# A change to a kernel

A Trainium2 kernel in Tile. Each change is traced through the code before it is run; then its result is given, and at the end why.

## The inputs

From the reference program:

~~~python
D_MODEL = 1024
BATCH = 1
SEQ = 1024
DEPTH = 1
DEC_BATCH = 8
DEC_SEQ = 4
PAST_LEN = 4096
PAGE_SIZE = 128
N_HEADS_A = 8
N_KV_A = 2
HD_A = 64
GROUP_A = N_HEADS_A // N_KV_A
WINDOW = 128
BLOCK = WINDOW
ROPE_THETA = 500000.0
ROPE_DIM = HD_A // 4
N_HEADS_R = 4
DK_R = 128
DV_R = 256
RET_CHUNK = 128
RET_THETA = 10000.0
D_FF = 3 * D_MODEL
CONV_W = 3
EPS = 1e-6
NEG_INF = -1e30
Q_A = N_HEADS_A * HD_A
KV_A = N_KV_A * HD_A
QK_R = N_HEADS_R * DK_R
V_R = N_HEADS_R * DV_R
D_IN = Q_A + 2 * KV_A + 2 * QK_R + 2 * V_R + 2 * D_MODEL
kernel_name = 'hybrid_swa_sink_retention_convffn_step'
_drawn_inputs = setup_inputs
def setup_inputs(seed: int = 0) -> dict:
    key = jax.random.key(seed)
    ks = jax.random.split(key, 20)
    F2 = 2 * D_FF
    def nrm(k, shape, scale):
        return jax.random.normal(k, shape, jnp.float32) * scale
    return {
        'x_prompt': nrm(ks[0], (BATCH, SEQ, D_MODEL), 1.0),
        'x_sample': nrm(ks[1], (DEC_BATCH, DEC_SEQ, D_MODEL), 1.0),
        'cache_k': nrm(ks[2], (DEPTH, DEC_BATCH, WINDOW, N_KV_A, HD_A), 1.0),
        'cache_v': nrm(ks[3], (DEPTH, DEC_BATCH, WINDOW, N_KV_A, HD_A), 1.0),
        'state_ret': nrm(ks[4], (DEPTH, DEC_BATCH, N_HEADS_R, DK_R, DV_R), 0.3),
        'state_conv': nrm(ks[5], (DEPTH, DEC_BATCH, CONV_W - 1, F2), 1.0),
        'w_in': nrm(ks[6], (DEPTH, D_MODEL, D_IN), D_MODEL ** -0.5),
        'attn_sinks': nrm(ks[7], (DEPTH, N_HEADS_A), 0.5),
        'w_a_proj': nrm(ks[8], (DEPTH, Q_A, D_MODEL), Q_A ** -0.5),
        'w_r_proj': nrm(ks[9], (DEPTH, V_R, D_MODEL), V_R ** -0.5),
        'w_o': nrm(ks[10], (DEPTH, D_MODEL, D_MODEL), D_MODEL ** -0.5),
        'g_pre_mix': 1.0 + nrm(ks[11], (DEPTH, D_MODEL), 0.05),
        'g_post_mix': 1.0 + nrm(ks[12], (DEPTH, D_MODEL), 0.05),
        'g_pre_ffn': 1.0 + nrm(ks[13], (DEPTH, D_MODEL), 0.05),
        'g_post_ffn': 1.0 + nrm(ks[14], (DEPTH, D_MODEL), 0.05),
        'w_up': nrm(ks[15], (DEPTH, D_MODEL, F2), D_MODEL ** -0.5),
        'conv_w': nrm(ks[16], (DEPTH, CONV_W, F2), CONV_W ** -0.5),
        'conv_b': nrm(ks[17], (DEPTH, F2), 0.01),
        'w_down': nrm(ks[18], (DEPTH, D_FF, D_MODEL), D_FF ** -0.5),
    }
def setup_inputs(seed=0):
    import zlib
    import numpy as np
    out = dict(_drawn_inputs(seed))
    spreads = {}
    factors = {'attn_sinks': 22.64, 'conv_b': 6.899}
    for name, (base, spread) in spreads.items():
        noise = np.random.default_rng([zlib.crc32(name.encode()), seed]).standard_normal(out[name].shape)
        drawn = base * np.exp(spread * noise) if base else spread * noise
        out[name] = __import__('jax').numpy.asarray(drawn.astype(out[name].dtype))
    for name, factor in factors.items():
        out[name] = (out[name] * factor).astype(out[name].dtype)
    return out
~~~

## The kernel

This version passes the check below. Parts that the changes do not touch are left out, as marked.

~~~python
import itertools
import numpy as np
from contextlib import ExitStack
import concourse.bass as bass
import concourse.tile as tile
from concourse import mybir
from concourse.masks import make_identity
F32 = mybir.dt.float32
F32R = mybir.dt.float32r
U32 = mybir.dt.uint32
AF = mybir.ActivationFunctionType
ALU = mybir.AluOpType
AX = mybir.AxisListType
PSUM = bass.MemoryType.PSUM
DRAM = bass.MemoryType.DRAM
P = 128
D = 1024
KD = D // P
SEQ = 1024
NB = 8
DB, DS = 8, 4
NS = DB * DS
T = NS + SEQ
SMP = 8
CHUNKS = [(0, 288), (288, 384), (672, 384)]
CTILES = [(8, 0, 1), (2, 3, 4), (5, 6, 7)]
LCHUNKS = [(0, 416), (416, 384), (800, 256)]
LTILES = [(8, 0, 1, 2), (3, 4, 5), (6, 7)]
PAST = 4096
DFF = 3072
F2 = 2 * DFF
NPAIR = DFF // P
SLICE = 4
EPS = 1e-6
NEG = -1e30
Q0, K0, V0, QR0, KR0, VR0, GR0, GA0, GM0 = (
    0, 512, 640, 768, 1280, 1792, 2816, 3840, 4864)
GAMMA = [1.0 - 2.0 ** (-5 - h) for h in range(4)]
DK_SCALE = 128.0 ** -0.5
def rows(tt):
    return NS if tt == SMP else P
def cols(tt):
    return slice(0, NS) if tt == SMP else slice(NS + P * tt, NS + P * tt + P)
def constants():
    f = np.float32
    pos = np.concatenate([np.tile(PAST + np.arange(DS), DB), np.arange(SEQ)]).astype(f)
# ... lines 47 to 55 left out
    rcos, rsin = np.cos(th).astype(f), np.sin(th).astype(f)
# ... lines 57 to 88 left out
A_SHUF = [i + 8 if i < 8 else (i - 8 if i < 16 else i) for i in range(32)]
R_SHUF = [i ^ 1 for i in range(32)]
NPRE = 3
N_T = 16
NGR = 3
NG1 = 3
NLAST = 2
A11, A12, A22, S1, S2, S3, S4 = range(7)
PORD = (A11, A12, S2, S3, A22, S1, S4)
HW = T // 4
ROWS_A22 = [(0, NS), (NS, P), (NS + P, HW - NS - P), (2 * HW + 8, P), (2 * HW + 8 + P, P)]
ROWS_S4 = [(HW, P), (HW + P, P), (2 * HW - 8, 16)]
LASTP = [(0, 136, [(3 * HW, 8), (3 * HW + 8, P)]), (136, 128, [(3 * HW + 136, P)])]
NU = 6 * DB
UW = NU + 2 + SEQ
def trunk(ctx, tc, I, O):
    nc = tc.nc
    mult, add, sub = ALU.mult, ALU.add, ALU.subtract
    V, S, G, TE = nc.vector, nc.scalar, nc.gpsimd, nc.tensor
    ld, st = nc.sync, nc.gpsimd
    def pool(name, bufs=1, stack=None, side="right", **kw):
        if stack is not None:
            kw.update(side=side, reuse_waits="tile")
        return (stack or ctx).enter_context(tc.tile_pool(name=name, bufs=bufs, **kw))
    w_in, w_up, w_down = I["w_in"][0], I["w_up"][0], I["w_down"][0]
# ... lines 114 to 116 left out
    gm_d = dram.tile([2 * KD, P, T], F32, name="gm_d")
    a_d = dram.tile([KD, P, T], F32, name="a_d")
    z_d = dram.tile([4, P, 7, 2, HW], F32, name="z_d")
    r_d = dram.tile([4, 1, P, KD, 2 * P], F32, name="r_d")
    new_d = dram.tile([2, NS, P], F32, name="new_d")
    x2_d = dram.tile([NB + 1, P, D], F32, name="x2_d")
    h_d = dram.tile([NPAIR, P, T], F32, name="h_d")
    t_d = dram.tile([NPAIR // 2, P, 4, 2, HW], F32, name="t_d")
    s_d = dram.tile([4, 3, P, KD, 2 * P], F32, name="s_d")
    cst = pool("cst")
    sml = pool("sml", 4)
    wraw = pool("wraw", 2)
    wsp = pool("wsp", 3)
    x_stack, t_stack, ps_stack, tr_stack, at_stack = (ExitStack() for _ in range(5))
    xpool = pool("xpool", stack=x_stack, side="left")
    tpool = pool("tpool", N_T, stack=t_stack, side="left")
    def ppool(name, bufs, stack):
        return pool(name, bufs, stack=stack, side="left", space=PSUM)
    pmm = ppool("pmm", 2, ps_stack)
    pa = ppool("pa", 3, ps_stack)
    pb = ppool("pb", 2, ps_stack)
    pc1 = ppool("pc1", 1, ps_stack)
    def TT(name, shape=(P, T), dt=F32):
        return tpool.tile(list(shape), dt, name=name, tag="T")
    gt_stack, rt_stack, ph_stack = ExitStack(), ExitStack(), ExitStack()
    gpool = pool("gpool", 2, stack=gt_stack)
    rpool = pool("rpool", 3, stack=rt_stack)
    def RT(name):
        return rpool.tile([P, 384], F32, name=name, tag="rope")
    def GT(name):
        return gpool.tile([P, 384], F32, name=name, tag="stage")
    def pin(ins):
        tc.keep_in_program_order(ins)
    PIN = [False]
    def pinned(ins):
        if PIN[0]:
            pin(ins)
    def psum(pl, tag, dt=F32):
        return pl.tile([P, 512], dt, name="ps_" + tag, tag=tag)
    def ps_mm():
        return psum(pmm, "mm")
    def ps_a(dt=F32):
        return psum(pa, "a", dt)
    def ps_b(dt=F32):
        return psum(pb, "b", dt)
    def ps_c(dt=F32):
        return psum(pc1, "c", dt)
    def ps_8(j=0):
        return psum(p8, "mt"[j])
    def ps_t():
        return ps_8(1)
    ident = cst.tile([P, P], F32, name="ident")
    make_identity(nc, ident)
    mhalf = cst.tile([P, 16], F32, name="mhalf")
    G.memset(mhalf, -0.5)
    X = (xpool.tile([P, KD, T], F32R, name="xh"), xpool.tile([P, KD, T], F32R, name="xl"))
    def f32(ap):
        return ap.bitcast(F32)
    def ew(eng, out, in0, in1, op):
        if eng is V:
            pinned(V.scalar_tensor_tensor(out=out, in0=in0, scalar=1.0, in1=in1, op0=mult, op1=op))
        else:
            eng.tensor_tensor(out=out, in0=in0, in1=in1, op=op)
    def split(hi, lo, src, eng=None):
        pinned(S.copy(out=hi, in_=src))
        ew(eng or V, lo, src, f32(hi), sub)
    def weights(k, n, parts, where=None, eng=None, later=None):
        raw = wraw.tile([P, k, n], F32, name="w_raw", tag="raw")
        for dst, src in parts:
            ld.dma_start(out=dst(raw), in_=src)
        if where is not None:
            tag = {"tag": "T"} if where is tpool else {"bufs": 2}
            hi = where.tile([P, k, n], F32R, name="w_hiT", **tag)
            lo = where.tile([P, k, n], F32R, name="w_loT", **tag)
        else:
            hi = wsp.tile([P, k, n], F32R, name="w_hi", tag="hi")
            lo = wsp.tile([P, k, n], F32R, name="w_lo", tag="lo")
# ... lines 194 to 199 left out
        return hi, lo
    def wcols(w, c0, n, r0=0, k=KD, **kw):
        src = w[r0:r0 + k * P, c0:c0 + n].rearrange("(k p) n -> p k n", p=P)
        return weights(k, n, [(lambda r: r, src)], **kw)
    def mm3(ps, wh, wl, xh, xl, start, stop, **kw):
        TE.matmul(ps, wh, xh, start=start, stop=False, **kw)
        TE.matmul(ps, wh, xl, start=False, stop=False, **kw)
        TE.matmul(ps, wl, xh, start=False, stop=stop, **kw)
    def sample_cols(t):
        for i in range(2):
            G.tensor_copy(out=t[:, :, NS * i:NS * i + NS], in_=X[i][:, :, 0:NS])
    def halves_of(t):
        return t.rearrange("p (j x c) -> p j x c", j=2, x=2)
    def actX(k, c0, n):
        return X[0][:, k, c0:c0 + n], X[1][:, k, c0:c0 + n]
    def gemm_chunk(w, act, c0, n, nk=KD, n0=0, ps=None):
        wh, wl = w
        ps = ps_mm() if ps is None else ps
        for k in range(nk):
            xh, xl = act(k, c0, n)
            mm3(ps[:, :n], wh[:, k, n0:n0 + P], wl[:, k, n0:n0 + P], xh, xl, k == 0, k == nk - 1)
        return ps[:, :n]
    def gemm(w, act, evac, nk=KD, n0=0):
        for ci, (c0, n) in enumerate(CHUNKS):
            evac(ci, c0, n, gemm_chunk(w, act, c0, n, nk, n0))
    def rsqrt_mean(ss, n, r, c):
        ms = sml.tile([P, 16], F32, name="ms")
        pinned(V.tensor_scalar(out=ms[:r, :c], in0=ss, scalar1=1.0 / n, scalar2=EPS, op0=mult, op1=add))
        rs = sml.tile([P, 16], F32, name="rs")
        G.tensor_tensor(out=rs[:r, :c], in0=ms[:r, :c], in1=mhalf[:r, :c], op=ALU.pow)
        return rs[:r, :c]
    def quad_sums(w, d, m, pt, kk, q):
        q = q[:, :, :2 * P]
        for u in range(2):
            r0, c0 = 1024 * pt + 512 * kk, (m + 4 * u) * P
            pin(ld.dma_start(out=q[:, :, u * P:u * P + P],
                             in_=w[r0:r0 + 512, c0:c0 + P].rearrange("(k p) n -> p k n", p=P)))
        a11, a12, a21, a22 = (q[:, r::2, u * P:u * P + P] for u in range(2) for r in range(2))
        ew(V, a22, a21, a22, add)
        ew(V, a21, a11, a21, sub)
        ew(V, a11, a22, a11, sub)
        ew(V, a12, a12, a11, sub)
        st.dma_start(out=d[m, pt, :, 4 * kk:4 * kk + 4], in_=q)
    def down_sums(n, q):
        quad_sums(w_down, s_d, n // 6, n // 2 % 3, n % 2, q)
    def quad_weights(raw, w, d, p, c, pt):
# ... lines 246 to 254 left out
        hi = wsp.tile([P, KD, P], F32R, name="w_hi", tag="hi")
        lo = wsp.tile([P, KD, P], F32R, name="w_lo", tag="lo")
        split(hi, lo, raw)
        return hi, lo
    def load_x(dst, tt):
        return ld.dma_start(out=dst, in_=xs_in if tt == SMP else xp[tt * P:(tt + 1) * P, :])
    def to_X(src, tt, psf, qs=None):
        n, c = rows(tt), cols(tt)
        per = min(KD, 512 // n)
        for q in range(KD // per) if qs is None else qs:
            ps = psf()
            for k in range(per):
                TE.transpose(ps[:, k * n:(k + 1) * n],
                             src[:, (per * q + k) * P:(per * q + k + 1) * P], ident[:n, :n])
            v = ps[:, :per * n].rearrange("p (k t) -> p k t", k=per)
            split(X[0][:, per * q:per * q + per, c], X[1][:, per * q:per * q + per, c], v)
    def bcast(vec, name):
        t = TT(name, (P, D))
        ld.dma_start(out=t, in_=vec.partition_broadcast(P))
        return t
    def rope(ps, c0, n, mask, cosT, sinT, out):
        sh = RT("sh")
        V.stream_shuffle(sh[:, :n], ps, mask)
        t1 = RT("t1") if out is None else out
        V.tensor_tensor(out=t1[:, :n], in0=ps, in1=cosT[:, c0:c0 + n], op=mult)
        V.tensor_tensor(out=sh[:, :n], in0=sh[:, :n], in1=sinT[:, c0:c0 + n], op=mult)
        V.tensor_tensor(out=t1[:, :n], in0=t1[:, :n], in1=sh[:, :n], op=add)
        return t1[:, :n]
    def norm_load(tt):
        xt = (TT("xt", (P, D)) if tt in (SMP, 0, 1) else p0.tile([P, D], F32, name="xt", bufs=2))[:rows(tt)]
        pin(load_x(xt, tt))
        return xt
    def norm_square(xt):
        n = xt.shape[0]
        xn = p0.tile([P, D], F32, name="xn", bufs=3)[:n]
        ss = sml.tile([P, 1], F32, name="ss")[:n]
        pinned(S.activation(xn, xt, AF.Square, accum_out=ss))
        return xn, ss
    def norm_scale(xn, xt, r, g, n=slice(0, D)):
        pinned(V.scalar_tensor_tensor(out=xn[:, n], in0=xt[:, n], scalar=r, in1=g, op0=mult, op1=mult))
    def norm_in(tt, xt=None):
        n = rows(tt)
        xt = norm_load(tt) if xt is None else xt
        xn, ss = norm_square(xt)
        norm_scale(xn, xt, rsqrt_mean(ss, D, n, 1), g_pre[:n])
        PIN[0] = False
        to_X(xn, tt, ps_a)
    attp = pool("attp", 1, stack=at_stack)
    p0 = pool("p0", 1, stack=ph_stack)
    g_row = p0.tile([1, D], F32, name="g_row")
    one = p0.tile([1, P], F32, name="one")
    V.memset(one, 1.0)
    x8 = norm_load(SMP)
    pin(ld.dma_start(out=g_row, in_=I["g_pre_mix"][0].partition_broadcast(1)))
    x0, x1 = norm_load(0), norm_load(1)
    g_pre = p0.tile([P, D], F32, name="g_pre")
# ... lines 311 to 314 left out
    kv8 = attp.tile([P, 2, 2, P], F32, name="kv8")
    kT8 = attp.tile([P, NS], F32, name="kT8")
    qs8 = attp.tile([P, 2, 4, NS], F32, name="qs8")
    G.memset(qs8, 0.0)
    halves = (slice(0, 64), slice(64, 128))
    def ev_k(ci, c0, n, ps):
        t = rope(ps, c0, n, A_SHUF, acos, asin, None)
        for v in range(2):
# ... lines 323 to 327 left out
        if ci != 1:
# ... lines 329 to 333 left out
            S.copy(out=kv8[:, 0, 1 - ci // 2, :], in_=ps2[:, :P])
    def ev_v(ci, c0, n, ps):
        t = RT("vT")[:, :n]
        S.copy(out=t, in_=ps)
# ... lines 338 to 352 left out
    def q_weights(j, **kw):
        def src(c0):
            return w_in[:, c0:c0 + 64].rearrange("(k p) n -> p k n", p=P)
        return weights(KD, P, [(lambda r: r[:, :, 0:64], src(64 * j)),
                               (lambda r: r[:, :, 64:128], src(256 + 64 * j))], **kw)
    def ev_q(j):
        def ev(ci, c0, n, ps):
            t = rope(ps, c0, n, A_SHUF, acos, asin, None)
            for v in range(2):
                a, b = halves[v], halves[1 - v]
                q = qS[j][v]
                S.activation(q[a, c0:c0 + n], t[a], AF.Copy, scale=0.125)
                V.scalar_tensor_tensor(out=q[b, c0:c0 + n], in0=t[a], scalar=0.125,
                                       in1=f32(q[a, c0:c0 + n]), op0=mult, op1=sub)
                if ci == 0:
                    S.activation(qs8[a, v, j, :], t[a, 0:NS], AF.Copy, scale=0.125)
        return ev
    def ev_gm(m):
        def ev(ci, c0, n, ps):
            t = GT("gstage")[:, :n]
            S.copy(out=t, in_=ps)
            st.dma_start(out=gm_d[m, :, c0:c0 + n], in_=t)
        return ev
    kS = [[TT("kS%d%d" % (s, v), dt=F32R) for v in range(2)] for s in range(2)]
    vS = [TT("vS%d" % v, (P, NB, P), F32R) for v in range(2)]
    qS = [[TT("qS%d%d" % (j, v), dt=F32R) for v in range(2)] for j in range(2)]
# ... lines 379 to 384 left out
    for t, nm in ((acos, "acos"), (asin, "asin")):
        for b in (0, 64):
            ld.dma_start(out=t[b:b + 16], in_=I[nm])
    PIN[0] = True
    hs = (slice(0, 512), slice(512, D))
    def gain(hf):
        pin(S.copy(out=g_pre[:, hs[hf]], in_=gps[hf]))
    xn8, ss8 = norm_square(x8)
    r8 = rsqrt_mean(ss8, D, NS, 1)
# ... lines 394 to 412 left out
    for tt in CTILES[1]:
        norm_in(tt)
    units.append((q_weights(0, eng=G), ev_q(0)))
    units.append((q_weights(1, where=tpool, eng=G), ev_q(1)))
    for ci, (c0, n) in enumerate(CHUNKS):
        for tt in CTILES[2] if ci == 1 else ():
            norm_in(tt)
        for w, ev in units:
            ev(ci, c0, n, gemm_chunk(w, actX, c0, n))
    ph_stack.close()
    ap = pool("ap", 1, stack=ph_stack)
    def AT(name, shape, dt=F32, **kw):
        return ap.tile(list(shape), dt, name=name, **kw)
    up = AT("up", (P, 2, P), U32)
    tri = AT("tri", (P, 1, P))
    dS = [AT("dS%d" % v, (P, NB - 1, P), F32R) for v in range(2)]
    dv = AT("dv", (P, NB - 1, P), tag="ph", bufs=2)
    V.tensor_tensor(out=dv, in0=vraw[:, 1:], in1=vraw[:, :NB - 1], op=sub)
    for v in range(2):
        a, b = halves[v], halves[1 - v]
        split(dS[v][:, :, a], dS[v][:, :, b], dv[:, :, a])
    negt = AT("negt", (P, 1, 1))
    ld.dma_start(out=up, in_=I["up"])
    ld.dma_start(out=tri, in_=I["tri"])
    G.memset(negt, NEG)
    sink = AT("sink", (P, 8))
    sinkc = AT("sinkc", (P, 2))
    sinks = I["attn_sinks"][0]
    ld.dma_start(out=sink, in_=sinks.partition_broadcast(P))
    for g in range(4):
        G.tensor_copy(out=sinkc[32 * g:32 * g + 32, :], in_=sink[32 * g:32 * g + 32, g::4])
    for s, nm in enumerate("kv"):
        st.dma_start(out=O[nm + "_prompt"][0, 0].rearrange("r k d -> r (k d)"), in_=kv8[:, s, 0, :])
        dst = O[nm + "_sample"][0].rearrange("b r k d -> b r (k d)")
        st.dma_start(out=new_d[s], in_=kv8[:NS, s, 1, :])
        st.dma_start(out=dst[:, P - DS:P, :], in_=new_d[s].rearrange("(b t) c -> b t c", t=DS))
    def attn_pair(jp, blk):
        c = cols(blk)
        comb = AT("comb", (P, 4, P + 1), bufs=2)
        G.tensor_copy(out=comb[:, :, P:].rearrange("p (v j) o -> p v (j o)", v=2),
                      in_=sink.rearrange("p (v a j) -> p a v j", v=2, a=2)[:, jp])
        for v in range(2):
            ps = ps_a().rearrange("p (j s) -> p j s", j=2)
            kc = slice(c.start - P, c.stop) if blk else slice(c.start, c.stop + P)
            for jj in range(2):
                q = qS[2 * jp + jj][v][:, c]
                for s in range(2):
                    TE.matmul(ps[:, jj, :], q, kS[s][v][:, kc], start=s == 0, stop=s == 1)
            cj = comb[:, 2 * v:2 * v + 2, :P]
            cur = ps[:, :, P:] if blk else ps[:, :, :P]
            S.copy(out=cj, in_=cur)
            V.copy_predicated(out=cj, mask=up, data=ps[:, :, :P] if blk else negt.broadcast_to([P, 2, P]))
        negm = sml.tile([P, 4], F32, name="negm")
        V.tensor_reduce(out=negm, in_=comb, axis=AX.X, op=ALU.max, negate=True)
        den = sml.tile([P, 4], F32, name="den")
        for h in range(4):
            S.activation(comb[:, h, :], comb[:, h, :], AF.Exp, bias=negm[:, h:h + 1],
                         accum_out=den[:, h:h + 1])
        V.reciprocal(out=den, in_=den)
        for h in range(4):
            S.mul(comb[:, h, :P], comb[:, h, :P], den[:, h:h + 1])
        pt = ps_b()
        for h in range(4):
            TE.transpose(pt[:, h * P:(h + 1) * P], comb[:, h, :P], ident)
        ph = AT("ph", (P, 2, 4, P), F32R, bufs=2)
        split(ph[:, 0], ph[:, 1], pt.rearrange("p (h q) -> p h q", h=4))
        if blk:
            pc = AT("pc", (P, 2, 4, P), F32R, bufs=2)
            for s in range(2):
                V.tensor_tensor(out=pc[:, s], in0=f32(ph[:, s]), in1=tri.broadcast_to([P, 4, P]), op=mult)
        po = ps_c().rearrange("p (v g q) -> p v g q", v=2, g=2)
        tmp = AT("pvt", (P, 2, P))
        for v in range(2):
            ops = [(vS[v][:, blk - 1, :], ph), (dS[v][:, blk - 1, :], pc)] if blk else [(vS[v][:, 0, :], ph)]
            for i, (w, pr) in enumerate(ops):
                for s in range(2):
                    TE.matmul(po[:, v], w, pr[:, s, 2 * v:2 * v + 2, :],
                              start=i == 0 and s == 0, stop=i == len(ops) - 1 and s == 1)
            a, b = halves[v], halves[1 - v]
            S.copy(out=tmp[a], in_=po[b, v])
            V.tensor_tensor(out=tmp[a], in0=po[a, v], in1=tmp[a], op=add)
        for jj in range(2):
            split(qS[2 * jp + jj][0][:, c], qS[2 * jp + jj][1][:, c], tmp[:, jj])
    for j in range(2, 4):
        qS.append([TT("qS%d%d" % (j, v), dt=F32R) for v in range(2)])
    for blk in range(NB):
        attn_pair(0, blk)
    for m in range(NG1):
        gemm(wcols(w_in, GA0 + m * P, P), actX, ev_gm(m))
    for j in (2, 3):
        gemm(q_weights(j), actX, ev_q(j))
    for blk in range(NB):
        attn_pair(1, blk)
    for m in range(NG1, 4):
        gemm(wcols(w_in, GA0 + m * P, P), actX, ev_gm(m))
    smask, cvt, ckT = TT("smask"), TT("cvt", (P, DB, P)), TT("ckT", (P, DB * P))
    ld.dma_start(out=smask, in_=I["smask"])
    ld.dma_start(out=cvt, in_=I["cache_v"][0].rearrange("b r k d -> r b (k d)"))
    ld.dma_start(out=ckT, in_=I["ckT"])
    o8 = AT("o8", (P, P), tag="o8")
    pT9 = AT("pT9", (P, P), tag="pvt")
    G.memset(pT9, 0.0)
    for v in range(2):
        sc = TT("sc", (P, T + 1))
        lq = qs8[:, v].rearrange("p g t -> p (g t)")
        for c0, n, rhs in ((0, 512, ckT[:, 0:512]), (512, 512, ckT[:, 512:]), (SEQ, NS, kT8)):
            ps = ps_a()
            TE.matmul(ps[:, :n], lq, rhs, start=True, stop=True)
            V.tensor_tensor(out=sc[:, c0:c0 + n], in0=ps[:, :n], in1=smask[:, c0:c0 + n], op=add)
        G.tensor_copy(out=sc[:, T:], in_=sinkc[:, v:v + 1])
        negm = sml.tile([P, 1], F32, name="negm8")
        V.tensor_reduce(out=negm, in_=sc, axis=AX.X, op=ALU.max, negate=True)
        den = sml.tile([P, 4], F32, name="den")[:, :1]
        S.activation(sc, sc, AF.Exp, bias=negm, accum_out=den)
        V.reciprocal(out=den, in_=den)
        V.tensor_scalar(out=sc, in0=sc, scalar1=den, scalar2=None, op0=mult)
        pT = AT("pT", (P, DB, P), tag="pc", bufs=2)
        for q in range(2):
            ps = ps_b()
            for i in range(4):
                TE.transpose(ps[:, i * P:(i + 1) * P], sc[:, (4 * q + i) * P:(4 * q + i + 1) * P], ident)
            S.copy(out=pT[:, 4 * q:4 * q + 4, :], in_=ps.rearrange("p (b q) -> p b q", q=P))
        ps = ps_b()
        TE.transpose(ps[:NS, :P], sc[:, SEQ:T], ident)
        S.copy(out=pT9[:NS, :], in_=ps[:NS, :P])
        a = halves[v]
        po = ps_c()
        for b in range(DB):
            TE.matmul(po[a, :P], cvt[:, b, a], pT[:, b, :], start=b == 0, stop=False)
        TE.matmul(po[a, :P], kv8[:, 1, 1, a], pT9, start=False, stop=True)
        S.copy(out=o8[a], in_=po[a, :P])
    for j in range(4):
        split(qS[j][0][:, 0:NS], qS[j][1][:, 0:NS], o8[:, NS * j:NS * j + NS])
    ph_stack.close()
    wap = pool("wap", 1, stack=ph_stack)
    ta = {p: [wap.tile([P, 2, 2, HW], F32R, name="ta%d%d" % (p, i)) for i in range(2)]
          for p in (S2, S3, A22)}
    def head_sums(kk):
        a, b = ([[f32(halves_of(qS[u][i]))[:, :, x] for x in range(2)] for i in range(2)]
                for u in (kk, kk + 2))
        t1, t3, t2, t4 = (t.rearrange("p (q j c) -> p q j c", q=2, j=2)[:, q]
                          for t in (TT("ts"), TT("ts")) for q in range(2))
        for t, (h1, h0), (l1, l0) in ((t1, (a[0][1], a[0][0]), (a[1][1], a[1][0])),
                                      (t3, (b[0][1], a[0][1]), (b[1][1], a[1][1]))):
            ew(V, t, h1, h0, sub)
            ew(V, t4, l1, l0, sub)
            ew(V, t, t, t4, add)
        split(*(halves_of(q)[:, :, 1] for q in qS[kk]), t1)
        ew(V, t2, b[0][1], t1, sub)
        ew(V, t2, t2, b[1][1], add)
        ew(V, t4, b[0][0], t2, sub)
        ew(V, t4, t4, b[1][0], add)
        for p, t in ((S2, t2), (S3, t3), (A22, t4)):
            split(ta[p][0][:, kk], ta[p][1][:, kk], t)
    for kk in range(2):
        head_sums(kk)
    for m in range(4, KD + NGR):
        gemm(wcols(w_in, GA0 + m * P, P), actX, ev_gm(m))
    def a_op(p, j, kk):
        if p in ta:
            return [t[:, kk, j] for t in ta[p]]
        r, half = {A11: (0, 0), A12: (1, 0), S1: (0, 1), S4: (1, 1)}[p]
        return [halves_of(t)[:, j, half] for t in qS[2 * r + kk]]
    def a_load(m):
        raw = wraw.tile([P, 4, 2, P], F32, name="w_raw", tag="raw")
        for u in range(2):
            for d in range(2):
                c0 = (m + 4 * u) * P
                src = w_a[256 * d:256 * d + 256, c0:c0 + P].rearrange("(g d) n -> d g n", d=64)
                ld.dma_start(out=raw[64 * d:64 * d + 64, :, u], in_=src)
        return raw
    def a_weights(raw):
        (a11, a12), (a21, a22) = ([raw[:, 2 * k:2 * k + 2, u] for k in range(2)] for u in range(2))
        s1, s2 = (wap.tile([P, 2, P], F32, name="s%d" % q) for q in range(2))
        n, two = 0, None
        def sp(src):
            nonlocal n, two
            if n % 2 == 0:
                nm = ("hi", "lo")[n // 2 % 2]
                two = wsp.tile([P, 2, 2, 2, P], F32R, name="w_" + nm, tag=nm)
            t = two[:, n % 2]
            n += 1
            split(t[:, 0], t[:, 1], src)
            return t
        yield sp(a11)
        ew(V, s1, a21, a22, add)
        ew(V, s2, s1, a11, sub)
        yield sp(s2)
        yield sp(a12)
        ew(V, a21, a11, a21, sub)
        yield sp(a21)
        yield sp(a22)
        yield sp(s1)
        ew(V, a12, a12, s2, sub)
        yield sp(a12)
    def a_pair(m):
        ws = a_weights(a_load(m))
        gts, cs = [], []
        for u in range(2):
            gt = TT("gm")
            ld.dma_start(out=gt, in_=gm_d[m + 4 * u])
            S.activation(gt, gt, AF.Sigmoid)
            gts.append(gt)
        cs = [TT("ca") for _ in range(2)]
        bk = {}
        for p in (A11, S2, A12, S3, A22, S1, S4):
            t = next(ws)
            for j in range(2):
                b, first = {A11: (0, True), A12: (0, False), S2: (1, True), S3: (1, False),
                            A22: (2, True), S1: (3, True), S4: (3, False)}[p]
                if first:
                    bk[b, j] = (ps_mm, ps_b, ps_a, ps_a)[b]()[:, :HW]
                ps = bk[b, j]
                for kk in range(2):
                    xh, xl = a_op(p, j, kk)
                    mm3(ps, t[:, 0, kk], t[:, 1, kk], xh, xl, first and kk == 0, kk == 1,
                        skip_group_check=not first)
                c11, c12, c21, c22 = (halves_of(c)[:, j, x] for c in cs for x in range(2))
                if p == A11:
                    S.copy(out=c22, in_=ps)
                elif p == S2:
                    V.tensor_tensor(out=c12, in0=ps, in1=c22, op=add)
                elif p == A12:
                    S.copy(out=c11, in_=ps)
                elif p == S3:
                    V.tensor_tensor(out=c22, in0=ps, in1=c22, op=add)
                elif p == A22:
                    V.tensor_tensor(out=c21, in0=ps, in1=c22, op=add)
                elif p == S1:
                    V.tensor_tensor(out=c22, in0=ps, in1=c22, op=add)
                else:
                    V.tensor_tensor(out=c12, in0=ps, in1=c12, op=add)
            if p in (S1, S4):
                u = int(p == S1)
                ew(V, cs[u], cs[u], gts[u], mult)
                st.dma_start(out=a_d[m + 4 * u], in_=cs[u])
    for m in range(4):
        a_pair(m)
    rcos, rsin = TT("rcos"), TT("rsin")
    ld.dma_start(out=rcos, in_=I["rcos"])
    ld.dma_start(out=rsin, in_=I["rsin"])
    def ret_qk(h):
        out = []
        for nm, base in (("qr", QR0), ("kr", KR0)):
            t = TT(nm)
            def ev(ci, c0, n, ps):
                rope(ps, c0, n, R_SHUF, rcos, rsin, t[:, c0:c0 + n])
            gemm(wcols(w_in, base + P * h, P), actX, ev)
            out.append(t)
        return out
    for nm in "kv":
        pin(st.dma_start(out=O[nm + "_sample"][0].rearrange("b r k d -> b r (k d)")[:, 0:P - DS, :],
                         in_=I["cache_" + nm][0].rearrange("b r k d -> b r (k d)")[:, DS:P, :]))
    ph_stack.close()
    at_stack.close()
    rp = pool("rp", 1, stack=ph_stack)
    def ST(name, shape, dt=F32, **kw):
        return rp.tile(list(shape), dt, name=name, **kw)
    osc = ST("osc", (P, 2, 4))
    kdec = ST("kdec", (P, 2, 4))
    bm = ST("bm", (P, DB))
    for nm, t in (("osc", osc), ("kdec", kdec), ("bm", bm)):
        ld.dma_start(out=t, in_=I[nm])
    xs8 = ST("xs8", (P, KD, 2 * NS), F32R)
    sample_cols(xs8)
    def rep(a):
        return a.rearrange("p (o t) -> p o t", o=1).broadcast_to([P, 4, NS])
    def z_sums(h, z, j):
        (b11, b12), (b21, b22) = ([halves_of(t)[:, j, x] for x in range(2)] for t in z)
        t1, t2, t3, t4 = (q[:, i] for q in (ST("zt", (P, 4, HW)),) for i in range(4))
        ew(V, t1, b12, b11, sub)
        ew(V, t3, b22, b12, sub)
        ew(V, t2, b22, t1, sub)
        ew(V, t4, b21, t2, sub)
        for i, t in enumerate((t1, t2, t3, t4)):
            st.dma_start(out=z_d[h, :, 3 + i, j], in_=t)
    for h in range(4):
        gL, gS = float(GAMMA[h] ** 128), float(GAMMA[h] ** 4)
        dm = ST("dm", (P, 2, P))
        ld.dma_start(out=dm, in_=I["dmask"][:, h])
        qr, kr = ret_qk(h)
        r8 = ST("r8", (P, 2, P))
        for i, t in enumerate((qr, kr)):
            S.copy(out=r8[:, i, :].rearrange("p (o t) -> p o t", o=4), in_=rep(t[:, 0:NS]))
        gt = [TT("gate%d" % e) for e in range(2)]
        for e in range(2):
            def ev(ci, c0, n, ps):
                S.activation(gt[e][:, c0:c0 + n], ps, AF.Silu)
            gemm(wcols(w_in, GR0 + 256 * h + P * e, P), actX, ev)
        vr = [[TT("vr", (P, 4, 256), F32R) for _ in range(2)] for _ in range(2)]
        v8 = ST("v8", (P, 256), F32R)
        wv = [wcols(w_in, VR0 + 256 * h, 256, 512 * i, 4) for i in range(2)]
        for tt in [SMP] + list(range(NB)):
            ps = ps_mm()[:, :256]
# ... lines 707 to 715 left out
            if tt == SMP:
                vs = ST("vs8", (P, 256), tag="o", bufs=3)[:NS]
                S.copy(out=vs, in_=ps[32:64])
                V.tensor_tensor(out=vs, in0=ps[0:32], in1=vs, op=add)
# ... lines 720 to 723 left out
            else:
                split(vr[0][tt // 4][:, tt % 4], vr[1][tt // 4][:, tt % 4], ps)
        def finish(o, tt):
            s, n, c = int(tt == SMP), rows(tt), cols(tt)
            g = osc[:n, s, h:h + 1]
            ssq = sml.tile([P, 1], F32, name="ss")[:n]
            junk = ST("junk_r", (P, 256), mybir.dt.bfloat16)[:n]
            S.activation(junk, o, AF.Square, scale=g, accum_out=ssq)
            r = rsqrt_mean(ssq, 256, n, 1)
            V.tensor_scalar(out=r, in0=r, scalar1=g, scalar2=None, op0=mult)
            V.tensor_scalar(out=o, in0=o, scalar1=r, scalar2=None, op0=mult)
            ps = ps_c()
            for e in range(2):
                TE.transpose(ps[:, e * P:e * P + n], o[:, e * P:(e + 1) * P], ident[:n, :n])
            for e in range(2):
                V.tensor_tensor(out=gt[e][:, c], in0=ps[:, e * P:e * P + n], in1=gt[e][:, c], op=mult)
        ps = ps_a()
        TE.matmul(ps[:, :P], r8[:, 1, :], r8[:, 0, :], start=True, stop=True)
        TE.transpose(ps[:, P:2 * P], r8[:, 1, :], ident)
        t8 = ST("t8", (P, 2, P), tag="o", bufs=3)
        V.tensor_tensor(out=t8[:, 0], in0=ps[:, :P], in1=dm[:, 1], op=mult)
        S.mul(t8[:, 1], ps[:, P:2 * P], kdec[:, 1, h:h + 1])
        h8 = ST("h8", (P, 3, P), F32R)
        S.copy(out=h8[:, 0:2], in_=t8)
        V.tensor_tensor(out=h8[64:, 0:2], in0=t8[64:], in1=f32(h8)[64:, 0:2], op=sub)
        S.copy(out=h8[:, 2], in_=r8[:, 0])
        V.tensor_tensor(out=h8[:, 2, NS:2 * NS], in0=r8[:, 0, NS:2 * NS], in1=f32(h8)[:, 2, NS:2 * NS],
                        op=sub)
# ... lines 752 to 780 left out
        V.tensor_tensor(out=os8[0:32], in0=os8[0:32], in1=t9[0:32], op=add)
# ... lines 782 to 828 left out
        st.dma_start(out=z_d[h, :, 2], in_=ho[:, :, 1])
    ZP = [(r, j, half) for j in range(2) for half in range(2) for r in range(2)]
    ZN = [0, 1, 2, 3, 4, 5, 6, 7, 0, 1, 2, 3, 6, 7]
    def z_place(n):
        r, j, half = ZP[ZN[n]]
        c = (2 * j + half) * HW
        return [x[:, 4 * r:4 * r + 4, c:c + HW] for x in X]
    def load_z(n, raw):
        if n >= 2 * len(PORD):
            return
        p, j = PORD[n // 2], n % 2
        op = {A11: 0, A12: 1, S4: 2, S1: 3, S2: 4, S3: 5, A22: 6}[p]
        nk = 3 if p in (A11, A12) else 4
        st.dma_start(out=raw[:, :nk], in_=z_d[:nk, :, op, j].rearrange("k p c -> p k c"))
        split(*(x[:, :nk] for x in z_place(n)), raw[:, :nk])
        if nk == 3:
            split(*(x[:, 3] for x in z_place(n)), halves_of(gt[op])[:, j, 0])
# ... lines 846 to 848 left out
    for ci, (c0, n) in enumerate(CHUNKS):
# ... lines 850 to 862 left out
    def load_zt(n):
        load_z(n, tr.tile([P, 4, HW], F32, name="t%d" % (n % 3)))
    for n in range(4, 8):
        load_zt(n)
    def merge(m, half):
        ga = [gpool.tile([P, 2, HW], F32, name=q) for q in ("g_in", "a_in")]
        for t, d in zip(ga, (gm_d[KD + m], a_d[m])):
            ld.dma_start(out=t, in_=halves_of(d)[:, :, half])
        S.activation(ga[0], ga[0], AF.Sigmoid)
        v = halves_of(Gr[m])[:, :, half]
        V.tensor_tensor(out=v, in0=v, in1=ga[0], op=mult)
        V.tensor_tensor(out=v, in0=v, in1=ga[1], op=add)
# ... lines 875 to 891 left out
    def merged_to_X(half):
        for j in range(2):
            c = (2 * j + half) * HW
            for k in range(KD):
                split(X[0][:, k, c:c + HW], X[1][:, k, c:c + HW], Gr[k][:, c:c + HW])
    wo, zb = [], {}
    for pi, p in enumerate(PORD):
        first = p not in (A12, S3, S4)
        for c in range(2):
            hi, lo = quad_weights(wraw.tile([P, KD, P], F32, name="w_raw", tag="raw"), w_r, r_d, p, c, 0)
# ... lines 902 to 925 left out
    def quad(j, r, half, a, b):
        c = (2 * j + half) * HW
        return [f32(x)[:, 4 * r:4 * r + 4, c + a:c + b] for x in X]
    def combos(j, a, b):
        b11, b12, b21, b22 = (quad(j, r, half, a, b) for r in range(2) for half in range(2))
        if j not in raws:
            raws[j] = [tr.tile([P, 4, HW], F32, name="t%d" % q) for q in range(3)]
        t2, t3, t = [x[:, :, a:b] for x in raws[j]]
        ew(V, t3, b22[0], b12[0], sub)
        ew(V, t, b22[1], b12[1], sub)
        ew(V, t3, t3, t, add)
        ew(V, t2, t3, b11[0], add)
        ew(V, t2, t2, b11[1], add)
        ew(V, t, b21[0], t2, sub)
        ew(V, t, t, b21[1], add)
    for tt in [0, 4, SMP, 1, 2, 3, 5, 6, 7]:
# ... lines 942 to 947 left out
        s2 = sml.tile([P, 2], F32, name="s2")[:r_]
# ... lines 949 to 965 left out
        V.tensor_tensor(out=s2[:, 0:1], in0=s2[:, 0:1], in1=s2[:, 1:2], op=add)
# ... lines 967 to 971 left out
        V.tensor_tensor(out=xt, in0=xt, in1=o, op=add)
        st.dma_start(out=x2_d[tt, :r_], in_=xt)
        s1 = sml.tile([P, 1], F32, name="ss")[:r_]
        S.activation(o, xt, AF.Square, accum_out=s1)
        r = rsqrt_mean(s1, D, r_, 1)
        V.scalar_tensor_tensor(out=o, in0=xt, scalar=r, in1=g_ffn[:r_], op0=mult, op1=mult)
# ... lines 978 to 987 left out
    u3p.tile([P, 208], F32, name="below_u", bufs=1)
    fup = pool("fup", 2, stack=f_stack, side="left")
    ex = {(p, j): epool.tile([P, 2, 4, HW], F32R, name="ex%d%d" % (p, j), tag="ex")
          for p, j in ((S2, 0), (S3, 0), (A22, 0), (S2, 1), (S3, 1), (A22, 1))}
    NSPL = [0]
    def w_split(src, eng):
        NSPL[0] += 1
        if NSPL[0] % 7 == 0:
            t = wsum.tile([P, 8, P], F32R, name="w7x")
        else:
            t = wsp.tile([P, 8, P], F32R, name="w7", tag=("hi", "lo")[NSPL[0] % 7 % 2])
        S.copy(out=t[:, 0:4], in_=src)
        ew(eng, t[:, 4:8], src, f32(t)[:, 0:4], sub)
        return t
    def up_weights(i):
        r = []
        for e, m in enumerate((i, NPAIR + i)):
            q = (2 * i + e) % 3
            raw = (u3p if q == 2 else wraw).tile([P, KD, P], F32, name="w_raw", tag="raw")
            ld.dma_start(out=raw, in_=w_up[:, m * P:m * P + P].rearrange("(k p) n -> p k n", p=P))
            r.append(raw)
        return r[0][:, 0:4], r[0][:, 4:8], r[1][:, 0:4], r[1][:, 4:8]
    def up_split(ws):
        a11, a12, a21, a22 = ws
        s1, s2 = [wsum.tile([P, 4, P], F32, name="s%d" % q) for q in range(2)]
# ... lines 1013 to 1023 left out
    def extra(j, a, b):
        t2, t3, t = [x[:, :, a:b] for x in raws[j]]
        for p, src in ((S2, t2), (S3, t3), (A22, t)):
            split(ex[p, j][:, 0, :, a:b], ex[p, j][:, 1, :, a:b], src)
    def t1(j, out, eng):
        t2, b22 = raws[j][0], quad(j, 1, 1, 0, HW)
        ew(eng, out, b22[0], t2, sub)
        ew(eng, out, out, b22[1], add)
    def to_b12(j, src):
        c = (2 * j + 1) * HW
        split(X[0][:, 0:4, c:c + HW], X[1][:, 0:4, c:c + HW], src)
    fconst = fcp.tile([P, 1056], F32, name="fconst")
# ... lines 1036 to 1038 left out
    ld.dma_start(out=fconst[:, :192], in_=I["cwT"])
    ld.dma_start(out=fconst[:, 192:960], in_=I["ctxT"])
    def xop(p, j, k):
        if (p, j) in ex:
            return ex[p, j][:, 0, k], ex[p, j][:, 1, k]
        r, half = {A11: (0, 0), A12: (1, 0), S1: (0, 1), S4: (1, 1)}[p]
        c = (2 * j + half) * HW
        return X[0][:, 4 * r + k, c:c + HW], X[1][:, 4 * r + k, c:c + HW]
    def smp(a):
        return a.rearrange("p (b t) -> p b t", t=DS)
    def u_dst(u, g, j, half):
        a = (2 * j + half) * HW
        return u[:, g, NU + 2 + max(a - NS, 0):NU + 2 + a + HW - NS]
    def u_tile(i):
        u = fup.tile([P, 2, UW], F32, name="u_ext")
        us = u[:, :, :NU].rearrange("p g (b x) -> p g b x", x=6)
        G.memset(u[:, :, NU:NU + 2], 0.0)
        for g in range(2):
            G.tensor_copy(out=us[:, g, :, 0:2], in_=csn[:, g, i, :].rearrange("p (b w) -> p b w", w=2))
        return u, us
    def evict(u, us, g, j, half, ps):
        if j == half == 0:
            S.copy(out=us[:, g, :, 2:6], in_=smp(ps[:, :NS]))
            ps = ps[:, NS:]
        S.copy(out=u_dst(u, g, j, half), in_=ps)
    ahead = {}
    def prepare(i):
        ws = up_split(up_weights(i))
        u, us = u_tile(i)
        ahead[i] = itertools.chain([next(ws) for _ in range(NPRE)], ws), u, us
# ... lines 1069 to 1102 left out
    XS = []
# ... lines 1104 to 1108 left out
    NH = 6 * len(PORD)
    def load_h(n):
# ... lines 1111 to 1120 left out
        raw = tr.tile([P, 4, HW], F32, name="t%d" % (n % 3))[:, :nk]
        st.dma_start(out=raw, in_=src[:nk].rearrange("k p c -> p k c"))
# ... lines 1123 to 1126 left out
    def conv(i, u, us):
# ... lines 1128 to 1130 left out
        cs = []
        for g in range(2):
            c = fp.tile([P, T], F32, name="c_out", bufs=3)
# ... lines 1134 to 1151 left out
        st.dma_start(out=h_d[i], in_=cs[1])
        g = hprev.pop()
        t23, t41 = (tr.tile([P, 4, HW], F32, name="t%d" % q) for q in range(2))
# ... lines 1155 to 1161 left out
    def eight(i):
        u, us = u_tile(i)
        for g in range(2):
            w = wcols(w_up, (g * NPAIR + i) * P, P)
            for j in range(2):
                for half in range(2):
                    ps = gemm_chunk(w, actX, (2 * j + half) * HW, HW, ps=ps_8(j))
                    evict(u, us, g, j, half, ps)
        return u, us
    plain = [eight(0)]
    extra(0, 0, HW)
    tmp = fp.tile([P, T], F32, name="c_out", bufs=3).rearrange("p (k x) -> p k x", k=4)
# ... lines 1174 to 1181 left out
    LOADS = {A11: (0, 1), S1: (2, 3), A12: (4, 5), S4: (6, 7)}
# ... lines 1183 to 1185 left out
    for i in range(len(plain), NPAIR):
# ... lines 1187 to 1192 left out
        if i < NPAIR - 2:
            down_sums(i - 2, tr.tile([P, 4, HW], F32, name="t2"))
        done = u
    def down_weights(p, c, pt):
        raw = (wraw if p == A11 and c == 0 else fd).tile([P, KD, P], F32, name="w_raw", tag="raw", bufs=2 if p == A11 and c == 0 else 4)
        return quad_weights(raw, w_down, s_d, p, c, pt)
    wfirst = [down_weights(A11, 0, pt) for pt in range(3)]
    conv(NPAIR - 1, *done)
    st.dma_start(out=O["conv_sT"], in_=fconst[:, 192:960])
    st.dma_start(out=O["conv_pT"], in_=fconst[:, 960:1056])
# ... lines 1203 to 1207 left out
    acc = {m: fd.tile([P, T], F32, name="acc%d" % m) for m in (4, 5, 6, 7, 0, 1, 2, 3)}
    def load_x2(r0, n):
        x2 = fd.tile([P, D], F32, name="x2", bufs=3)[:n]
        src = x2_d[SMP, :NS] if r0 == 0 else x2_d.rearrange("t p d -> (t p) d")[r0 - NS:r0 - NS + n]
        ld.dma_start(out=x2, in_=src)
        return x2
    def final(r0, n, x2, end=False):
        dst = ys if r0 == 0 else O["y_prompt"][0, r0 - NS:r0 - NS + n]
        y = fp.tile([P, D], F32, name="y", tag="c_out", bufs=3)[:n]
        s2 = sml.tile([P, 2], F32, name="s2")[:n]
# ... lines 1218 to 1225 left out
        V.tensor_tensor(out=s2[:, 0:1], in0=s2[:, 0:1], in1=s2[:, 1:2], op=add)
# ... lines 1227 to 1237 left out
    def norm(n, end=False):
        for _ in range(n):
            i = rdone[0]
            rdone[0] += 1
            final(*rws[i], x2s[i], end)
            if i + 3 < len(rws):
                x2s.append(load_x2(*rws[i + 3]))
    def C(m, u, j, half):
        c = (2 * j + half) * HW
        return acc[m + 4 * u][:, c:c + HW]
# ... lines 1248 to 1263 left out
        hi, lo = down_weights(p, c, pt) if w is None else w
# ... lines 1265 to 1278 left out
    for pi, p in enumerate(PORD[:-1]):
        if p == A22:
            g_pf = fd.tile([P, D], F32, name="g_pf")
# ... lines 1282 to 1307 left out
        V.tensor_tensor(out=c12, in0=banks[1, 1, 1], in1=c12, op=add)
# ... lines 1309 to 1314 left out
_INS = ["x_prompt", "x_sample", "cache_k", "cache_v", "state_ret", "state_conv", "w_in",
        "attn_sinks", "w_a_proj", "w_r_proj", "w_o", "g_pre_mix", "g_post_mix", "g_pre_ffn",
        "g_post_ffn", "w_up", "conv_w", "conv_b", "w_down"]
_OUTS = [("y_prompt", (1, 1024, 1024)), ("y_sample", (8, 4, 1024)),
# ... lines 1319 to 1322 left out
def build(arrays):
    import concourse.bacc as bacc
    nc = bacc.Bacc("TRN2", target_bir_lowering=False, num_devices=1)
    ins = {k: nc.dram_tensor("in_" + k, a.shape, mybir.dt.from_np(a.dtype),
                             kind="ExternalInput").ap() for k, a in arrays.items()}
    outs = {k: nc.dram_tensor("out_" + k, s, F32, kind="ExternalOutput").ap() for k, s in _OUTS}
    with tile.TileContext(nc, schedule_with_timeline_sim=True) as tc:
        with ExitStack() as ctx:
            trunk(ctx, tc, ins, outs)
    return nc
def lay_in(inputs):
    a = {k: np.ascontiguousarray(inputs[k]) for k in _INS}
    w = np.concatenate([a.pop("conv_w")[0], a.pop("conv_b")])
    a["cwT"] = np.ascontiguousarray(w.reshape(4, 2, NPAIR, P).transpose(3, 1, 0, 2).reshape(P, 192))
    c = a.pop("state_conv")[0].reshape(2 * DB, 2, NPAIR, P)
    a["ctxT"] = np.ascontiguousarray(c.transpose(3, 1, 2, 0).reshape(P, 768))
    a["ckT"] = np.ascontiguousarray(a["cache_k"][0].transpose(2, 3, 0, 1).reshape(P, DB * P))
    a.update(constants())
    return a
def lay_out(got):
    got["conv_prompt"] = got["conv_pT"].reshape(P, 2, F2 // P).transpose(1, 2, 0).reshape(1, 1, 2, F2)
    got["conv_sample"] = (got["conv_sT"].reshape(P, F2 // P, 2 * DB).transpose(2, 1, 0)
                          .reshape(1, DB, 2, F2))
    return tuple(np.ascontiguousarray(got[k]) for k in
                 ("y_prompt", "y_sample", "k_prompt", "v_prompt", "ret_prompt", "conv_prompt",
                  "k_sample", "v_sample", "ret_sample", "conv_sample"))
def kernel(**inputs):
    from concourse.bass_utils import run_bass_kernel_spmd
    arrays = lay_in(inputs)
    nc = build(arrays)
    r = run_bass_kernel_spmd(nc, [{"in_" + k: a for k, a in arrays.items()}], core_ids=[0])
    return lay_out({k: r.results[0]["out_" + k] for k, _ in _OUTS})
~~~

## The check

Each version is built for the chip and then run in the instruction-level simulator with its race detector on. The run must end, and the outputs must be finite and agree with the reference within bounds. A version can fail by a data race, a semaphore race, a deadlock, NaN or inf, wrong values, a read of memory that it has not written, or a refusal by the build. The simulator fills memory that was never written with NaN and refuses most reads of bytes that still belong to an earlier tile. Tile gives a tile its slot at its first write; tiles of one tag take their slots in the order in which the code first writes them, while other ready work may be reordered; a deadlock over slots is found when the kernel is built.

## Change 1, to the kernel above

~~~diff
--- before.py
+++ after.py
@@ -436,7 +436,7 @@
     ld.dma_start(out=tri, in_=I["tri"])
     G.memset(negt, NEG)
     sink = AT("sink", (P, 8))
-    sinkc = AT("sinkc", (P, 2))
+    sinkc = attp.tile([P, 2], F32, name="sinkc")
     sinks = I["attn_sinks"][0]
     ld.dma_start(out=sink, in_=sinks.partition_broadcast(P))
     for g in range(4):
@@ -505,6 +505,31 @@
         attn_pair(1, blk)
     for m in range(NG1, 4):
         gemm(wcols(w_in, GA0 + m * P, P), actX, ev_gm(m))
+    ta = {}
+    def head_sums(kk, j):
+        a, b = ([[f32(halves_of(qS[u][i]))[:, j, x] for x in range(2)] for i in range(2)]
+                for u in (kk, kk + 2))
+        ts = halves_of(TT("ts"))
+        t1, t3, t2, t4 = (ts[:, u, x] for u in range(2) for x in range(2))
+        for t, (h1, h0), (l1, l0) in ((t1, (a[0][1], a[0][0]), (a[1][1], a[1][0])),
+                                      (t3, (b[0][1], a[0][1]), (b[1][1], a[1][1]))):
+            ew(V, t, h1, h0, sub)
+            ew(V, t4, l1, l0, sub)
+            ew(V, t, t, t4, add)
+        split(*(halves_of(q)[:, j, 1] for q in qS[kk]), t1)
+        ew(V, t2, b[0][1], t1, sub)
+        ew(V, t2, t2, b[1][1], add)
+        ew(V, t4, b[0][0], t2, sub)
+        ew(V, t4, t4, b[1][0], add)
+        for p, t in ((S2, t2), (S3, t3), (A22, t4)):
+            split(ta[p][0][:, kk, j], ta[p][1][:, kk, j], t)
+    ph_stack.close()
+    ap = pool("ap2", 1, stack=ph_stack)
+    ta[S2] = [TT("ta%d%d" % (S2, i), (P, 2, 2, HW), F32R) for i in range(2)]
+    for p in (S3, A22):
+        ta[p] = [ap.tile([P, 2, 2, HW], F32R, name="ta%d%d" % (p, i)) for i in range(2)]
+    for kk in range(2):
+        head_sums(kk, 1)
     smask, cvt, ckT = TT("smask"), TT("cvt", (P, DB, P)), TT("ckT", (P, DB * P))
     ld.dma_start(out=smask, in_=I["smask"])
     ld.dma_start(out=cvt, in_=I["cache_v"][0].rearrange("b r k d -> r b (k d)"))
@@ -543,31 +568,23 @@
         S.copy(out=o8[a], in_=po[a, :P])
     for j in range(4):
         split(qS[j][0][:, 0:NS], qS[j][1][:, 0:NS], o8[:, NS * j:NS * j + NS])
-    ph_stack.close()
-    wap = pool("wap", 1, stack=ph_stack)
-    ta = {p: [wap.tile([P, 2, 2, HW], F32R, name="ta%d%d" % (p, i)) for i in range(2)]
-          for p in (S2, S3, A22)}
-    def head_sums(kk):
-        a, b = ([[f32(halves_of(qS[u][i]))[:, :, x] for x in range(2)] for i in range(2)]
-                for u in (kk, kk + 2))
-        t1, t3, t2, t4 = (t.rearrange("p (q j c) -> p q j c", q=2, j=2)[:, q]
-                          for t in (TT("ts"), TT("ts")) for q in range(2))
-        for t, (h1, h0), (l1, l0) in ((t1, (a[0][1], a[0][0]), (a[1][1], a[1][0])),
-                                      (t3, (b[0][1], a[0][1]), (b[1][1], a[1][1]))):
-            ew(V, t, h1, h0, sub)
-            ew(V, t4, l1, l0, sub)
-            ew(V, t, t, t4, add)
-        split(*(halves_of(q)[:, :, 1] for q in qS[kk]), t1)
-        ew(V, t2, b[0][1], t1, sub)
-        ew(V, t2, t2, b[1][1], add)
-        ew(V, t4, b[0][0], t2, sub)
-        ew(V, t4, t4, b[1][0], add)
-        for p, t in ((S2, t2), (S3, t3), (A22, t4)):
-            split(ta[p][0][:, kk], ta[p][1][:, kk], t)
     for kk in range(2):
-        head_sums(kk)
+        head_sums(kk, 0)
     for m in range(4, KD + NGR):
         gemm(wcols(w_in, GA0 + m * P, P), actX, ev_gm(m))
+    rcos, rsin = TT("rcos"), TT("rsin")
+    ld.dma_start(out=rcos, in_=I["rcos"])
+    ld.dma_start(out=rsin, in_=I["rsin"])
+    def ret_qk(h):
+        out = []
+        for nm, base in (("qr", QR0), ("kr", KR0)):
+            t = TT(nm)
+            def ev(ci, c0, n, ps):
+                rope(ps, c0, n, R_SHUF, rcos, rsin, t[:, c0:c0 + n])
+            gemm(wcols(w_in, base + P * h, P), actX, ev)
+            out.append(t)
+        return out
+    qk0 = ret_qk(0)
     def a_op(p, j, kk):
         if p in ta:
             return [t[:, kk, j] for t in ta[p]]
@@ -583,7 +600,7 @@
         return raw
     def a_weights(raw):
         (a11, a12), (a21, a22) = ([raw[:, 2 * k:2 * k + 2, u] for k in range(2)] for u in range(2))
-        s1, s2 = (wap.tile([P, 2, P], F32, name="s%d" % q) for q in range(2))
+        s1, s2 = (ap.tile([P, 2, P], F32, name="s%d" % q) for q in range(2))
         n, two = 0, None
         def sp(src):
             nonlocal n, two
@@ -648,18 +665,6 @@
                 st.dma_start(out=a_d[m + 4 * u], in_=cs[u])
     for m in range(4):
         a_pair(m)
-    rcos, rsin = TT("rcos"), TT("rsin")
-    ld.dma_start(out=rcos, in_=I["rcos"])
-    ld.dma_start(out=rsin, in_=I["rsin"])
-    def ret_qk(h):
-        out = []
-        for nm, base in (("qr", QR0), ("kr", KR0)):
-            t = TT(nm)
-            def ev(ci, c0, n, ps):
-                rope(ps, c0, n, R_SHUF, rcos, rsin, t[:, c0:c0 + n])
-            gemm(wcols(w_in, base + P * h, P), actX, ev)
-            out.append(t)
-        return out
     for nm in "kv":
         pin(st.dma_start(out=O[nm + "_sample"][0].rearrange("b r k d -> b r (k d)")[:, 0:P - DS, :],
                          in_=I["cache_" + nm][0].rearrange("b r k d -> b r (k d)")[:, DS:P, :]))
@@ -690,7 +695,7 @@
         gL, gS = float(GAMMA[h] ** 128), float(GAMMA[h] ** 4)
         dm = ST("dm", (P, 2, P))
         ld.dma_start(out=dm, in_=I["dmask"][:, h])
-        qr, kr = ret_qk(h)
+        qr, kr = ret_qk(h) if h else qk0
         r8 = ST("r8", (P, 2, P))
         for i, t in enumerate((qr, kr)):
             S.copy(out=r8[:, i, :].rearrange("p (o t) -> p o t", o=4), in_=rep(t[:, 0:NS]))
~~~

### Trace

1. The diff, in order.
 - `sinkc` moves from pool `ap` to `attp`, shape [P, 2].
 - A new `head_sums(kk, j)` handles one half `j` and uses one `TT("ts")` in place of two.
 - `ph_stack.close()` comes earlier, and `ap` is rebound to pool `ap2`. `ta[S2]` becomes two `TT` tiles (tag "T"). `ta[S3]` and `ta[A22]` become four `ap2` tiles. `head_sums(kk, 1)` runs before the sample attention.
 - The old `wap` pool and old `head_sums` go. `head_sums(kk, 0)` stays after the `o8` splits.
 - `rcos`, `rsin`, `ret_qk` and a new `qk0 = ret_qk(0)` move ahead of `a_pair`. They hold four "T" tiles.
 - `s1`, `s2` of `a_weights` move to `ap`. The retention loop takes `ret_qk(h) if h else qk0`.

2. `sinkc`. It is written by `G.tensor_copy(out=sinkc[32 * g:32 * g + 32, :], ...)` for g = 0..3, which covers partitions 0 to 127. It is read by `G.tensor_copy(out=sc[:, T:], in_=sinkc[:, v:v + 1])`, after `ap` has closed. Does the tile outlive that close? `attp` sits on `at_stack`, closed only after the `a_pair` loop, so it does. Of the other tiles of the first `ap`, `up`, `tri`, `negt` and `sink` are read only in `attn_pair`, whose last call precedes the close, and `dv` and `dS` are not read after the close either.

3. The rebinding of `ap`. `AT` looks up `ap` when called, so `o8`, `pT9` and `pT` now come from `ap2`. `pT9` is zeroed by `G.memset(pT9, 0.0)` before `pT9[:NS]` is filled. `pT` is written in two halves of four blocks, q = 0 and 1, before the matmuls. `o8` is filled at `a = halves[v]` for v = 0 and 1. Each is written before it is read.

4. Space in `ap2`, per partition: four `ta` tiles of 4224 B make 16896, `s0` and `s1` 2048, `o8` and `pvt` 1024, `pc` 2 x 4096 = 8192; total 28160 B. The first `ap` holds at least dS 7168, ph 8192, pc 8192, comb 4128, up 1024, pvt 1024 and tri 512, which is 30240 B. The new pool is smaller than one that already fits in that place. The only other growth is the small `sinkc` in `attp`.

5. Does the early `head_sums(kk, 1)` read sample columns not yet rewritten? `halves_of` splits 1056 columns into 2 x 2 x 264. Index j = 1 covers columns 528 to 1055, and its `split` writes 792 to 1055. The sample splits write columns 0 to 31, which lie in j = 0, x = 0. `head_sums(kk, 0)` comes after them. The two halves share no columns, and the attention outputs for 528 to 1055 are complete after `attn_pair(1, 7)`.

6. Arithmetic of the new `head_sums`. `ts[:, u, x]` gives four distinct [P, 264] pieces, and `t1, t3, t2, t4` take them in the old order. `t3` reads `a[0][1]` and `a[1][1]` before `split(*(halves_of(q)[:, j, 1] ...), t1)` overwrites them. `ta[p][i][:, kk, j]` is written for all kk, j in {0, 1}, and `a_op` reads `t[:, kk, j]`. Values and indices match.

7. Tag "T" has `N_T = 16` slots. What is live at each stage? After the second `attn_pair` sweep, the four kS, two vS, `acos` and `asin` are done, leaving the eight qS tiles. `ta[S2]` makes 10. `smask`, `cvt`, `ckT` and two `sc` make 15 at most, with the short-lived `ts` tiles waiting for releases that do come. By `head_sums(kk, 0)` the count drops to 10 plus `ts`, so no stall arises up to that point.

8. Then `rcos`, `rsin`, and `qr`, `kr` from `qk0`: 10 + 4 = 14. Can any of these 14 be released before `a_pair(0)` ends?
 - The qS tiles: `a_op` reads qS[0], qS[1] for A11 and S1, and qS[2], qS[3] for A12 and S4, in every m = 0..3. All eight stay.
 - `ta[S2]`: read at product S2 of every m, last at m = 3.
 - `rcos`, `rsin`: read by `ret_qk(1)` to `ret_qk(3)` in the retention loop.
 - `qr`, `kr`: read in the retention loop at h = 0, by `S.copy(out=r8[:, i, :]...)` at least; further lines there are left out.

9. `a_pair(0)`, first trip. `ld.dma_start(out=gt, in_=gm_d[m + 4 * u])` for u = 0 and 1 takes slots 15 and 16. Product A11 ends in `S.copy(out=c22, in_=ps)`, the first write of `cs[1]`, which needs a seventeenth slot; `cs[0]` needs an eighteenth at `S.copy(out=c11, in_=ps)`. The two `gm` tiles are freed only after `ew(V, cs[u], cs[u], gts[u], mult)`, which needs `cs`. The count is 8 + 2 + 4 + 2 + 2 = 18 against 16.

10. Could reordering free slots? `rcos` and `rsin` wait for `ret_qk(1)`, whose `qr` tile is a "T" tile first written after the `ca` tiles, and first writes within a tag keep code order. That pair therefore cannot be released first. Without it the other 16 live tiles leave no room unless `qr` and `kr` both go too; then 12 + 4 would just fit. The h = 0 code that must drain them stands behind `vr` and `gate` tiles, also of tag "T" and later in order; the exact later reads are in left-out lines. Their early `r8` copies alone also target pool `rp`, opened after `at_stack.close()` over space whose `ap2` tiles (`ta[S3]`, `ta[A22]`) `a_pair` still reads, though which bytes overlap is not printed. In the old order `rcos` to `kr` followed `a_pair`, so the peak was 8 + 2 + 2 = 12 for one pair. The cycle is `ca` waits for a slot, the slot waits for readers that come after `ca`.

11. The remaining places. `ret_qk(0)` still reads X before the retention loop, with `rpool` and `wraw` as before. `qk0` is a list of two and unpacks into `qr, kr`. `s1`, `s2` in `ap2` keep their single slots per name. None of these changes the finding.

12. Weighing. The moved sinks, the split head sums and `ap2` hold up. The two `ta[S2]` tiles together with the four rotary and q/k tiles bring tag "T" to 18 live tiles against 16 slots in the first `a_pair`. This holds in code order, and the reordering examined in step 10 does not plausibly free the slots. The forecast is a slot deadlock, met while the kernel is being built.

Verdict before the run: it deadlocks (chance of passing: 4 in 100).

### Result

The version deadlocked.

~~~text
DeadlockException: Deadlock detected!
Tile w_raw_3821 (needed by I-3822, InstDMACopy from kernel.py::599) is waiting for a slot of tag 'raw' of pool 'wraw' (bufs=2); all of that tag's slots are held by w_raw_3527, w_raw_3674.
Tile ca_3392 (needed by I-3405, InstTensorCopy from kernel.py::649) is waiting for a slot of tag 'T' of pool 'tpool' (bufs=16); all of that tag's slots are held by gm_3385, gm_3388, kr_3283, qS00_142, qS01_143, qS10_144, qS11_145, qS20_871, qS21_872, qS30_873, qS31_874, qr_3186, rcos_3182, rsin_3183, ta40_2365, ta41_2366.
Tile w_hi_3689 (needed by I-3690, InstTensorCopy from kernel.py::181) is waiting for a slot of tag 'hi' of pool 'wsp' (bufs=3); all of that tag's slots are held by w_hi_3468, w_hi_3542, w_hi_3615.
Tile w_lo_3655 (needed by I-3656, InstTensorCopy from kernel.py::181) is waiting for a slot of tag 'lo' of pool 'wsp' (bufs=3); all of that tag's slots are held by w_lo_3434, w_lo_3508, w_lo_3581.
Tile ps_a_3497 (needed by I-3498, InstMatmult from kernel.py::205) is waiting for a slot of tag 'a' of pool 'pa' (bufs=3); all of that tag's slots are held by ps_a_3471, ps_a_3479, ps_a_3489.
Tile ps_mm_3545 (needed by I-3546, InstMatmult from kernel.py::205) is waiting for a slot of tag 'mm' of pool 'pmm' (bufs=2); all of that tag's slots are held by ps_mm_3398, ps_mm_3406.
Tile ps_b_3565 (needed by I-3566, InstMatmult from kernel.py::205) is waiting for a slot of tag 'b' of pool 'pb' (bufs=2); all of that tag's slots are held by ps_b_3418, ps_b_3426.
If the tiles on a line above must be live at the same time, raise bufs= for their tag or give some of them another tag.
  line 1357, in kernel: nc = build(arrays)
  line 1334, in build: with tile.TileContext(nc, schedule_with_timeline_sim=True) as tc:
~~~

## Trying a fix

Step 9 found it: `ca_3392` is the seventeenth "T" tile, wanted at I-3405 while `gm_3385`, `gm_3388` and the 14 tiles of step 8 hold all 16 slots. Two fewer are needed; staging the gates in `gpool` supplies that without growing `ap2` or undoing the move.

~~~diff
--- before.py
+++ after.py
@@ -625,10 +625,4 @@
     def a_pair(m):
         ws = a_weights(a_load(m))
-        gts, cs = [], []
-        for u in range(2):
-            gt = TT("gm")
-            ld.dma_start(out=gt, in_=gm_d[m + 4 * u])
-            S.activation(gt, gt, AF.Sigmoid)
-            gts.append(gt)
         cs = [TT("ca") for _ in range(2)]
         bk = {}
@@ -662,5 +656,9 @@
             if p in (S1, S4):
                 u = int(p == S1)
-                ew(V, cs[u], cs[u], gts[u], mult)
+                for c0, n in CHUNKS:
+                    gt = GT("gm")[:, :n]
+                    ld.dma_start(out=gt, in_=gm_d[m + 4 * u, :, c0:c0 + n])
+                    S.activation(gt, gt, AF.Sigmoid)
+                    ew(V, cs[u][:, c0:c0 + n], cs[u][:, c0:c0 + n], gt, mult)
                 st.dma_start(out=a_d[m + 4 * u], in_=cs[u])
     for m in range(4):
~~~

With the gates in the two existing "stage" slots, tag "T" peaks at 14 + 2 = 16. Each chunk of at most 384 columns frees its slot after one multiply, and a later pair's `ca` tiles wait only for stores of the pair before. The three chunks cover all 1056 columns, and no pool grows. The risk is the zero margin in "T", and a second fault in the retention loop or its left-out lines that this deadlock hid. Chance of passing: 85 in 100.

The patched version passed the check.

The run confirms that two fewer "T" tiles suffice: the build ends and the check passes with the sum at 16 of 16. The patch cures the fault and keeps every part of the change. It gives up whole gates held ready during the products, since only two chunks fit in "stage", and it leaves "T" no spare slot. Its two hunks were tested together only, and the patched version was not run on a chip.

## Why change 1 failed

The rule is that a tile whose tag has no free slot waits until a tile of that tag is released, and that first writes within a tag keep code order; the task states the order, and the message shows the wait. Before the change, `ta` sat in pool `wap` and `rcos`, `rsin`, `qr` and `kr` were made after the `a_pair` loop, so the loop had slots of "T" to spare.

On a chip. The build stops while the instructions are being ordered, so no program exists and nothing reaches a chip.

The trace in hindsight. Steps 8 and 9 decided it, and their total of 18 stands.

Two false steps. Step 9 says "`cs[0]` needs an eighteenth at `S.copy(out=c11, in_=ps)`". Products run A11, S2, A12, so `cs[0]` is first written at S2, by `V.tensor_tensor(out=c12, in0=ps, in1=c22, op=add)`. Step 2 says that `sink` is read only in `attn_pair`; the `G.tensor_copy` that fills `sinkc` reads it too, also before the close, so nothing follows from it.

Step 10 rested in part on left-out retention lines, and step 12 summed it up as "does not plausibly free the slots". The message settles that doubt: the rotary, q and k tiles are all still held. Step 7 took `acos` and `asin` as "T" tiles, though the lines that make them are left out.

To carry over. When a change moves tiles into a shared tag or makes them ahead of a loop, add the tiles of that tag that must be live together at the loop's peak, those the loop itself makes included, and compare the sum with its slots. If the sum is larger, check whether any holder can be released without the write that would wait.
